# A change to a kernel

A Trainium2 kernel in raw Bass. Each change is traced through the code before it is run; then its result is given, and at the end why.

## The inputs

From the reference program:

~~~python
D_MODEL = 1024
BATCH = 1
SEQ = 512
DEPTH = 2
GRID_W = 64
CTX_LEN = 256
N_MIXERS = 2
GLA_HEADS = 4
GLA_DK = D_MODEL // 2
GLA_DV = D_MODEL
GLA_DK_HEAD = GLA_DK // GLA_HEADS
GLA_DV_HEAD = GLA_DV // GLA_HEADS
GLA_LOW_RANK = 16
GLA_GATE_NORM = 16.0
GLA_CHUNK = 64
ROPE_BASE = 10000.0
NA_HEADS = 16
NA_HEAD_DIM = D_MODEL // NA_HEADS
NA_KH = 8
NA_KW = 16
D_FF = 2816
CONV_W = 3
EPS = 1e-6
MLA_HEADS = 8
QK_NOPE_DIM = 64
QK_ROPE_DIM = 32
QK_HEAD_DIM = QK_NOPE_DIM + QK_ROPE_DIM
V_HEAD_DIM = 64
Q_LORA_RANK = 384
KV_LORA_RANK = 256
ROPE_THETA = 10000.0
Q_BLOCK = 128
RWKV_HEAD_DIM = 64
RWKV_HEADS = 4
RWKV_WIDTH = RWKV_HEADS * RWKV_HEAD_DIM
DECAY_LORA = 64
AAA_LORA = 64
GATE_LORA = 128
MV_LORA = 32
GN_EPS = 64e-5
CONV_WIDTH = 256
CONV_K = 3
D_FF_2 = 4 * D_MODEL
N_BRANCH = 3
NORM_EPS = 1e-6
GATE_COLS = N_BRANCH * D_MODEL
MLA_COLS = Q_LORA_RANK + KV_LORA_RANK + QK_ROPE_DIM
RWKV_COLS = 3 * RWKV_WIDTH + DECAY_LORA + AAA_LORA + GATE_LORA
def setup_inputs(seed=0):
    out = dict(first_inputs(seed))
    for name, value in second_inputs(seed + 1).items():
        if name != "x":
            out[name + "_2"] = value
    return out
def setup_inputs(seed=0):
    import zlib
    import numpy as np
    out = dict(_drawn_inputs(seed))
    spreads = {}
    factors = {'norm1_g': 4.235,
     'norm2_g': 4.04,
     'ffn_conv_b': 6.329,
     'gla_a_b': 3.822,
     'gla_norm_g': 7.955,
     'na_rpb': 8.0,
     'mla_q_a_norm_2': 8.0,
     'mla_kv_a_norm_2': 6.423,
     'mla_q_norm_2': 8.0,
     'mla_k_norm_2': 8.0,
     'rwkv_w2_2': 5.763,
     'rwkv_a0_2': 4.202,
     'rwkv_k_k_2': 2.858,
     'rwkv_k_a_2': 2.706,
     'rwkv_ln_w_2': 3.156,
     'rwkv_ln_b_2': 8.0,
     'rwkv_v_mu_2': 3.514,
     'rwkv_v0_2': 7.405}
    for name, (base, spread) in spreads.items():
        noise = np.random.default_rng([zlib.crc32(name.encode()), seed]).standard_normal(out[name].shape)
        drawn = base * np.exp(spread * noise) if base else spread * noise
        out[name] = __import__('jax').numpy.asarray(drawn.astype(out[name].dtype))
    for name, factor in factors.items():
        out[name] = (out[name] * factor).astype(out[name].dtype)
    return out
~~~

## The kernel

This version passes the check below. Parts that the changes do not touch are left out, as marked.

~~~python
import itertools
import numpy as np
import concourse.bass as bass
import concourse.mybir as mybir
F32 = mybir.dt.float32
I32 = mybir.dt.int32
FR = mybir.dt.float32r
ALU = mybir.AluOpType
ACT = mybir.ActivationFunctionType
AX = mybir.AxisListType
D = 1024
TL, TC = 512, 256
TA = TL + TC
NEG = -1e30
HG = 4
CH = 128
# ... lines 17 to 28 left out
    at, out = 0, {}
# ... lines 30 to 37 left out
    at, out = 0, {}
# ... lines 39 to 42 left out
def bc(ap, axis, n):
    dims = [list(x) for x in ap.ap]
    dims.insert(axis, [0, n])
    return bass.AP(ap.tensor, ap.offset, dims)
# ... lines 47 to 52 left out
    def at(self, *key):
        if not key or key[0] is None:
            return None, 0
        if not self.sem:
            return None, 0
        return self.sem[key[0]], self.count[key]
# ... lines 59 to 64 left out
    def then_inc(self, sem, by):
        return self
class Port:
# ... lines 68 to 82 left out
    def wait_ge(self, sem, n):
        if sem is None or n <= self.seen.get(sem.name, 0):
            return
        self.seen[sem.name] = n
        if self.eng is not None:
            self.eng.wait_ge(sem, n)
# ... lines 89 to 97 left out
    def mm(self, o, l, r, start, stop):
        return self.eng.matmul(o, lhsT=l, rhs=r, start=start, stop=stop) if self.eng else Nothing()
# ... lines 100 to 103 left out
    def f(self, o, i, func, bias=0.0, scale=1.0, total=None):
        self.behind()
        return self.eng.activation(o, i, func, bias=bias, scale=scale, accum_out=total) if self.eng else Nothing()
    def tt(self, o, a, b, op):
        self.behind()
        return self.eng.tensor_tensor(o, a, b, op) if self.eng else Nothing()
    def ts(self, o, a, s1, s2, op0, op1):
        self.behind()
        if self.eng is None:
            return Nothing()
        return self.eng.tensor_scalar(o, a, s1, s2, op0, op1) if s2 is not None else self.eng.tensor_scalar(o, a, s1, None, op0)
    def stt(self, o, a, s, b, op0, op1):
        self.behind()
        return self.eng.scalar_tensor_tensor(out=o, in0=a, scalar=s, in1=b, op0=op0, op1=op1) if self.eng else Nothing()
# ... lines 118 to 123 left out
    def recip(self, o, i):
        self.behind()
        return self.eng.reciprocal(o, i) if self.eng else Nothing()
# ... lines 127 to 150 left out
        self.ev, self.PS, self.ids, self.size, self.freed, self.i = ev, PS, ids, size, freed, 0
# ... lines 152 to 155 left out
        before = []
# ... lines 157 to 161 left out
def program(nc, T, out, ctx):
    ev = Events()
    at = ev.at
# ... lines 165 to 171 left out
    Xt = ctx.enter_context(nc.sbuf_tensor("Xt", [128, 8 * TA], F32))
    SV = ctx.enter_context(nc.sbuf_tensor("SV", [128, NV], F32))
    MODt = ctx.enter_context(nc.sbuf_tensor("MODt", [128, 2 * 96], F32))
    AT = ctx.enter_context(nc.sbuf_tensor("AT", [128, 4 * 16], F32))
    KC = ctx.enter_context(nc.sbuf_tensor("KC", [128, 128 * 3], F32))
# ... lines 177 to 179 left out
    NBt = ctx.enter_context(nc.sbuf_tensor("NBt", [128, 2 * TA + 2 * TL], F32))
# ... lines 181 to 187 left out
    scr = ctx.enter_context(nc.sbuf_tensor("scr", [128, SCR], F32))
    def one_pass(name, o, n):
        return nc.alloc_sbuf_tensor_at(name, [128, n], FR, offset=at_ + 4 * o)
    FF = [one_pass("ffn_h", 0, 16 * TA), one_pass("ffn_g", 16 * TA, 16 * TA), one_pass("ffn_w", 32 * TA, 4 * 2048)]
    GF = [one_pass(n, 8 * TA + o, m) for n, o, m in (("mrg_m", 16 * TL, 8 * TL), ("mrg_n", 8 * TL, 8 * TL))]
    PF = [one_pass("mix_h", 16 * TA, 8 * TA), one_pass("mix_l", 8 * TA, 8 * TA)]
    NF = [one_pass("na_h", 0, 8 * TA), one_pass("na_l", 8 * TA + 4096, 8 * TA), one_pass("na_w", 8 * TA + 10240, 6144)]
# ... lines 195 to 197 left out
    X = Xt[:, :].rearrange("p (k t) -> p k t", k=8)
    H = Ht[:, :].rearrange("p (k t) -> p k t", k=8)
    ident, ones, bd64 = KC[:, 0:128], KC[:, 128:256], KC[:, 256:384]
    acc, rstd = NBt[:, 0:TA], NBt[:, TA:2 * TA]
    sqt = [NBt[:, 2 * TA + i * TL:2 * TA + i * TL + TL] for i in range(2)]
    MOD = [MODt[:, 96 * i:96 * i + 96].rearrange("p (n s) -> p n s", s=2) for i in range(2)]
# ... lines 204 to 207 left out
    LAT, CTX, LOW = (TC, TL), (0, TC), (0, TL)
    def like(x, o):
        return x if len(o.shape) == 2 else x.rearrange("p (a b) -> p a b", a=o.shape[1])
    def V(name, j=0, n=1):
        o, _ = VS[name]
        return SV[:, o + j:o + j + n]
# ... lines 214 to 224 left out
    def psum(*key):
        b, size = ev.bank.get(key, (0, 1))
        return PS[:, 512 * b:512 * (b + size)]
    def stream(sp, key, freed, parts):
        i = turn["slot"] % NSLOT
        turn["slot"] += 1
        before = turn["used"].get(i)
# ... lines 232 to 236 left out
        for W, k0, nk, c0, cw in parts:
            v = ring[:, o:o + nk * cw].rearrange("p (k c) -> p k c", k=nk)
            src = W[k0 * 128:(k0 + nk) * 128, c0:c0 + cw].rearrange("(k p) c -> p k c", p=128)
# ... lines 240 to 242 left out
    def loaded(*key):
        return at(f"w{ev.slot.get(key, 0)}_in", *key)
    def slot(key, *parts):
        o, got = ev.slot.get(key, 0) * SLOT, []
        for nk, cw in parts:
# ... lines 248 to 250 left out
    def raw(key, n):
        o = ev.slot.get(key, 0) * SLOT
        return ring[:, o:o + n]
# ... lines 254 to 256 left out
    class Split:
        def __init__(self, name, specs, at_, n, done, size=SLOT):
# ... lines 259 to 270 left out
        def act(self, act, upto):
            for j in range(self.made["act"], min(upto, len(self.specs))):
                W, k0, nk, c0, cw = self.specs[j]
                act.wait_ge(*loaded(self.name, j))
                if j >= self.n:
                    act.wait_ge(*at(*self.done(j - self.n)))
                act.f(self.view(j, 0), raw((self.name, j), nk * cw), ACT.Copy).then_inc(*act.up("w_hi", self.name, j))
                self.made["act"] = j + 1
        def dve(self, dve, upto):
            for j in range(self.made["dve"], min(upto, len(self.specs))):
                W, k0, nk, c0, cw = self.specs[j]
                dve.wait_ge(*at("w_hi", self.name, j))
# ... lines 283 to 289 stand in the diff
        for t in range(nt):
            for s in range(len(segs)):
                o[t, s], before = ring_.take(*freed(t, s))
# ... lines 293 to 311 stand in the diff
    def square_act(act, st, n, s, seg, z):
        t0, tn = seg
        if n == 0:
            act.f(acc[:, t0:t0 + tn], X[:, n, t0:t0 + tn], ACT.Square, scale=1 / 32).then_inc(*act.up("sq", st, n, s))
        else:
            act.f(sqt[z][:, 0:tn], X[:, n, t0:t0 + tn], ACT.Square, scale=1 / 32).then_inc(*act.up("sq", st, n, s))
    def square_add(e, name, st, n, s, seg, z):
        t0, tn = seg
        e.wait_ge(*at("sq", st, n, s))
        e.tt(acc[:, t0:t0 + tn], acc[:, t0:t0 + tn], sqt[z][:, 0:tn], ALU.add).then_inc(*e.up(name, st, n, s))
    def chunked(z, n):
        return z[:, 0:128 * n].rearrange("p (c t) -> p c t", c=n)
    def rs_at(seg):
        return rs8[:, seg[0] // 128:(seg[0] + seg[1]) // 128]
    def sums_pe(pe, o, src, n):
        for c in range(n):
            t = pe.mm(o[:, 2 * c:2 * c + 2], src[:, 128 * c:128 * c + 128], ones[:, 0:2], True, True)
        return t
    def sums_of(o, n):
        return o[:, 0:2 * n].rearrange("p (c w) -> p c w", w=2)[:, :, 0]
    def rstd_pe(pe, rg, st, segs, names):
        for s, (t0, tn) in enumerate(segs):
            o, before = rg.take("rs_v", st, s, 0)
            emptied(pe, before)
            pe.wait_ge(*at("ones"))
            pe.wait_ge(*at(names[s], st, 7, s))
            sums_pe(pe, o, acc[:, t0:t0 + tn], tn // 128).then_inc(*pe.up("rs_full", st, s))
    def rows_pe(pe, rg, st, segs):
        for s, (t0, tn) in enumerate(segs):
            o, before = rg.take("nx", st, 7, s)
            emptied(pe, before)
            pe.wait_ge(*at("rs_v", st, s, 2))
            pe.mm(o[:, 0:tn], ones, rstd[:, t0:t0 + tn], True, True).then_inc(*pe.up("rs_full", st, s, "row"))
    def rstd_dve(dve, st, segs):
        for s, seg in enumerate(segs):
# ... lines 347 to 350 left out
        for s, seg in enumerate(segs):
# ... lines 352 to 354 left out
    def rstd_act(act, st, segs):
        for s, seg in enumerate(segs):
            act.wait_ge(*at("rs_v", st, s, 1))
            act.f(rs_at(seg), rs_at(seg), ACT.Sqrt).then_inc(*act.up("rstd", st, s))
    def rstd_of(st, s, tn):
        return psum("nx", st, 7, s)[:, 0:tn]
    def norm_dve(dve, st, segs, gain, shift, lo):
        late, z = [], 0
        def low():
            k, s, y = late.pop(0)
            hi_, lo_ = lo(k, *segs[s])
            y = like(y, lo_)
            hi_ = hi_ if len(hi_.shape) == len(lo_.shape) else like(hi_, lo_)
# ... lines 368 to 372 left out
        for k in range(8):
            for s, (t0, tn) in enumerate(segs):
# ... lines 375 to 377 left out
                dve.stt(y, X[:, k, t0:t0 + tn], gain(k, s), rstd_of(st, s, tn), ALU.mult,
                        ALU.mult).then_inc(*dve.up("nx", st, k, s))
# ... lines 380 to 384 left out
    def norm_act(act, st, segs, shift, hi):
        z = 0
        for k in range(8):
            for s, (t0, tn) in enumerate(segs):
                act.wait_ge(*at("nx", st, k, s))
                o, y = hi(k, t0, tn)[0], sqt[z % 2][:, 0:tn]
                y = like(y, o)
                z += 1
                if shift is not None:
# ... lines 394 to 399 stand in the diff
    def ada_sp(sp, i, g0, g1):
        for g in range(g0, g1):
            for half in range(2):
                stream(sp, ("ada", i, g, half), ("ada_pe", "ada_full", i, g, half), [(T["ada_w"][i], 4 * half, 4, g * 512, 512)])
            for _ in range(6):
                yield
    def ada_pe(pe, rg, i, g0, g1):
        for g in range(g0, g1):
# ... lines 408 to 410 left out
            for half in range(2):
                v, = slot(("ada", i, g, half), (4, 512))
                pe.wait_ge(*loaded("ada", i, g, half))
# ... lines 414 to 457 left out
    O = ga(8 * TA).rearrange("p (k t) -> p k t", k=8)
# ... lines 459 to 463 left out
    QK = [ga(2 * TA).rearrange("p (w t) -> p w t", w=2) for _ in range(2)]
# ... lines 465 to 476 left out
    S = [[ga(256), ga(256)], [ga(256), ga(256)]]
# ... lines 478 to 482 left out
    LC = (LAT, CTX)
# ... lines 484 to 522 left out
    def gla_plan():
        steps, got = gla_steps(), []
        for n, lane_a, lane_b in G_SEGS:
# ... lines 526 to 531 left out
            for m, c in enumerate(front):
# ... lines 533 to 540 left out
                na = 0
# ... lines 542 to 586 left out
    def gla_sp(sp):
# ... lines 588 to 592 left out
        W = T["gla_w_in"][0]
# ... lines 594 to 624 left out
        for half in range(2):
            load_mod(0, half)
        run(gla_run(lambda k: idles(LEV + 2), lambda k: idles(6), lambda h: idles(3), lambda h: tile("qk", h, 22), lambda h: tile("v", h, 13),
                    lambda h: idles(22), lambda h: idles(3), lambda h: idles(14), lambda h: tile("finish", h, 23), mods))
    def gla_pe(pe):
        rg = banks(range(8))
# ... lines 631 to 635 left out
        for s, (t0, tn) in enumerate(LC):
# ... lines 637 to 692 left out
        def ready(h):
            for _ in range(3):
                yield
# ... lines 696 to 855 left out
        for part, _ in enumerate(gla_run(levels, chunks, inputs, qk, v, gates, ready, back, finish, mods)):
# ... lines 857 to 868 left out
        gain, shift = ada_gain(0, 0, [0, 1])
# ... lines 870 to 937 left out
        def ready(h):
            for _ in range(3):
                yield
# ... lines 941 to 1024 left out
        gain, shift = ada_gain(0, 0, [0, 1])
# ... lines 1026 to 1030 left out
        for s, (t0, tn) in enumerate(LC):
# ... lines 1032 to 1077 left out
        def ready(h):
            dve.wait_ge(*at("decay_exp", "kde", h, 1))
            dve.wait_ge(*at("gla_made", "g_in", h, 1, 1))
            dve.tt(kd(h, 1), QK[h % 2][:, 1, :], kd(h, 1), ALU.mult).then_inc(*dve.up("decay", "kd", h, 1))
            for _ in range(3):
                yield
# ... lines 1084 to 1216 left out
    def gla_pool(pool):
        for n in range(1, 8):
            square_add(pool, "ss_p", "g", n, 1, CTX, 1)
        def qk(h):
# ... lines 1221 to 1238 left out
        def ready(h):
# ... lines 1240 to 1252 left out
        def levels(k):
            h, seg = g_items[k]
            qk = QK[h % 2]
# ... lines 1256 to 1278 left out
    FW = 32 * TA + 4 * SLOT - 8 * TA
    fac = [scr[:, FW + z * TA:FW + z * TA + TA] for z in range(2)]
    f_col = [0, 1]
    def ffn_groups(i):
        got = [("out", 0, 2 * n, 8) for n in range(4)]
        for f0, nf in FCUTS:
# ... lines 1285 to 1291 left out
        for what, f0, n, nk in ffn_groups(i):
# ... lines 1293 to 1301 left out
    def ffn_segs(i):
        return (LAT, CTX) if i == 0 else (LAT,)
# ... lines 1304 to 1317 left out
    Hs = lambda k, t0, tn: ff_at(FF[0], k, t0, tn)
    Gs = lambda k, t0, tn: ff_at(FF[1], k, t0, tn)
    def freed_by(i, j, what, f0, n):
        st = f"f{i}"
        if what in ("out", "down"):
            return lambda t, s: ("x", st, what, f0, n + t, s)
        if what == "gate":
            return lambda t, s: ("cv", st, f0 + n + t, s)
        return lambda t, s: ("gv", st, f0 + n + t, s)
    def ffn_sp(sp, i):
# ... lines 1328 to 1347 stand in the diff
        split.act(act, 1)
        for k in range(8):
# ... lines 1350 to 1396 stand in the diff
                squares(j, what, f0, n, "na" if i == 0 else "fin")
        if i:
            m_in_act(act, 0, 1)
        act.end(st)
    def j_down(i, f0):
        return [j for j, g in enumerate(ffn_groups(i)) if g[0] == "down" and g[1] < f0][-1]
    def j_value(i):
        return [j for j, g in enumerate(ffn_groups(i)) if g[0] == "value"][-1]
    def ffn_dve(dve, i):
        st, segs, split = f"f{i}", ffn_segs(i), ffn_split(i)
        dve.after("gla" if i == 0 else "na")
        split.dve(dve, 1)
        for k in range(8):
            for s, (t0, tn) in enumerate(segs):
                hi, lo = mix_at(i, k, t0, tn)
                dve.wait_ge(*at("mix_hi", i, k, s))
# ... lines 1413 to 1455 stand in the diff
    naa = Arena()
    NO = naa(8 * TL).rearrange("p (k t) -> p k t", k=8)
# ... lines 1458 to 1460 left out
    VX = [naa(9 * 128).rearrange("p (c e) -> p c e", c=9) for _ in range(2)]
    Pm = [naa(1024).rearrange("p (h t) -> p h t", h=2) for _ in range(2)]
# ... lines 1463 to 1468 stand in the diff
    NKEY = (0, 64, 192, 256)
    V_AT = [TC + 128 * c for c in range(4)] + [TC + 64 + 128 * c for c in range(3)] + [0, 128]
# ... lines 1471 to 1476 stand in the diff
        for it, (tl, m) in enumerate(na_work):
            if m == 0:
                bg = project(tl + 1)
            spread(it)
# ... lines 1481 to 1494 left out
    def na_sp(sp):
        W = T["na_w_qkv"][0]
        todo = [(p, tl) for tl in range(8) for p in ("qk", "v")]
# ... lines 1498 to 1509 left out
        def scores(it):
            if it < 3:
                sp.after("f0")
            else:
                sp.wait_ge(*at("na_max", "n_mx", it - 3, 1))
            sp.dma(nbias[it % 3], T["na_bias"][it]).then_inc(*sp.up(f"ld_bias{it % 3}", it))
# ... lines 1516 to 1523 stand in the diff
        def three(o, wh, wl, c, k):
            pe.mm(o, wh[:, k, :], nhh[:, k, c], k == 0, False)
            pe.mm(o, wh[:, k, :], nhl[:, k, c], False, False)
            return pe.mm(o, wl[:, k, :], nhh[:, k, c], False, k == 7)
        def product(tl, name, full, wh, wl, t0, tn, per, between=None):
            o, before = cur["rg"].take("na_made", *name)
            emptied(pe, before)
            for k in range(8):
                pe.wait_ge(*at("nl", "na", k, int(t0 == 0)))
                t = three(o[:, 0:tn], wh, wl, slice(t0, t0 + tn), k)
                if k == 7:
                    t.then_inc(*pe.up("na_in_full", *full))
# ... lines 1536 to 1539 left out
        def turned(tl, groups):
            pe.wait_ge(*at("na_made", "n_vt", tl, 1))
            for g in groups:
                o, before = cur["rg"].take("na_made", "n_vx", tl, g)
                emptied(pe, before)
                for c in range(3):
# ... lines 1546 to 1555 stand in the diff
                return
            pe.wait_ge(*at("na_lo", "qk", tl))
# ... lines 1558 to 1564 stand in the diff
        def scores(it):
            tl, m = na_work[it]
            u = tl % 2
# ... lines 1568 to 1571 left out
            pe.wait_ge(*at("na_made", "n_in", tl, 2))
# ... lines 1573 to 1585 left out
        def values(it):
# ... lines 1587 to 1592 left out
            pe.wait_ge(*at("na_made", "n_vx", tl, 2))
# ... lines 1594 to 1598 left out
        pe.end("na")
    def na_act(act):
        act.after("f0")
# ... lines 1602 to 1613 stand in the diff
            if tl:
                act.wait_ge(*at("na_in_full", "nvx_full", tl - 1, 2))
            act.f(VT[:, t0:t0 + tn], psum("na_made", "n_vt", tl, s)[:, 0:tn], ACT.Copy).then_inc(*act.up("na_made", "n_vt", tl, s))
        def turned(tl, groups):
            for g in groups:
                act.wait_ge(*at("na_in_full", "nvx_full", tl, g))
                if tl >= 2:
                    act.wait_ge(*at("no_full", 4 * (tl - 2) + 3))
# ... lines 1622 to 1628 stand in the diff
                turned(tl - 1, (0, 1))
            if tl == 8:
                yield
                turned(tl - 1, (2,))
                yield
                return
            for (what, j, (t0, tn)), n in zip(NQK, (4, 4, 2)):
# ... lines 1636 to 1640 left out
                act.wait_ge(*at("na_in_full", "n_full", tl, j))
                if tl >= 2:
                    act.wait_ge(*at("ns_full", 4 * (tl - 2) + 3))
                act.f(QT[tl % 2] if what == "q" else KTt[tl % 2][:, t0:t0 + tn], psum("na_made", "n_in", tl, j)[:, 0:tn], ACT.Copy,
                      scale=64 ** -0.5 if what == "q" else 1.0).then_inc(*act.up("na_made", "n_in", tl, j))
# ... lines 1646 to 1651 left out
        def scores(it):
# ... lines 1653 to 1657 left out
            for hf in range(2):
                act.f(Pm[z][:, hf, :], o[:, 512 * hf:512 * hf + 512], ACT.Exp, bias=nst[z][:, 2 + hf:3 + hf],
                      total=nst[z][:, 4 + hf:5 + hf]).then_inc(*(act.up("n_ex", it) if hf else act.up("n_ex")))
        na_turns(project, idle, scores, idle, idle, ahead=True)
# ... lines 1662 to 1669 stand in the diff
            dve.wait_ge(*at("ns_full", it))
            dve.wait_ge(*at(f"ld_bias{it % 3}", it))
# ... lines 1672 to 1674 left out
            dve.ts(nst[z][:, 2:4], nst[z][:, 0:2], -1.0, None, ALU.mult, None).then_inc(*dve.up("na_max", "n_mx", it, 2))
        def spread(it):
            z = it % 2
            dve.wait_ge(*at("n_ex", it))
            dve.recip(nst[z][:, 4:6], nst[z][:, 4:6]).then_inc(*dve.up("n_sc"))
            for hf in range(2):
                dve.ts(Pm[z][:, hf, :], Pm[z][:, hf, :], nst[z][:, 4 + hf:5 + hf], None, ALU.mult, None).then_inc(*dve.up("n_sc", it, hf))
# ... lines 1682 to 1694 left out
    def na_parts(k, t0, tn):
        return [by_cols(z[:, k, t0:t0 + tn]) if t0 else z[:, k, t0:t0 + tn] for z in (nhh, nhl)]
    def na_pool(pool):
        pool.after("f0")
        def split_pool(p, tl):
            o, n = (0, 2048) if p == "qk" else (4096, 1024)
            hi, lo = NF[2][:, o:o + n], NF[2][:, o + n:o + 2 * n]
            pool.wait_ge(*at("na_hi", p, tl))
            for c in range(0, n, 512):
# ... lines 1704 to 1714 stand in the diff
            yield from idles(5)
        na_turns(project, idle, idle, idle, idle)
        pool.end("na")
    r_sum, q_sum = acc[:, TC:TA], rstd[:, TC:TA]
    def final_pe(pe):
        rg = banks(range(4, 8))
        for j, (x, name) in enumerate(((r_sum, ("ss_p", "fin", 7, 0)), (q_sum, ("ssg", 7)))):
# ... lines 1722 to 1724 left out
            sums_pe(pe, o, x, 4).then_inc(*pe.up("fin_full", j))
        for j, x in enumerate((r_sum, q_sum)):
# ... lines 1727 to 1729 left out
            pe.mm(o, ones, x, True, True).then_inc(*pe.up("fin_full", j, "row"))
    def final_dve(dve):
# ... lines 1732 to 1744 left out
        for k in range(9):
# ... lines 1746 to 1749 left out
            if k:
                hi, lo = h2_at(k - 1)
# ... lines 1752 to 1779 left out
    def tile_pe(pe, l, o, n, key, turns):
        wl, wh = halved(n, *key)
        pe.wait_ge(*at("t_lo", *key))
        for k in range(8):
            hi, lo = h2_at(k)
# ... lines 1785 to 1815 left out
    sa.at = a_at
# ... lines 1817 to 1836 left out
    def mla_turns(front, pair, spread, scores, flip, values, side, ahead=False):
# ... lines 1838 to 1862 left out
    def mla_sp(sp, l):
        W = T["w_in"][l]
        for j, (k0, nk) in enumerate(M_CUT):
            stream(sp, ("m_in", l, j), ("mla_in_full", "mi_k", l, j) if j < 2 else ("mla_in_full", "mi_full", l, M_ORDER[-1]), [(W, k0, nk, 3072, 672)])
        cv = lambda j: stream(sp, ("cv", l, j), ("cv_full", l, j), [(W, 0, 8, 4768 + 128 * j, 128)])
# ... lines 1868 to 1919 left out
    def merge_dve(dve, l, gate, first, early=0, behind=0):
# ... lines 1921 to 1942 left out
        rg = banks(range(8))
# ... lines 1944 to 2059 left out
            def take(self, *key):
                return cur["side"].take(*key)
# ... lines 2062 to 2065 left out
                for t in tile_pe(pe, l, o, 1024, ("cv", l, j), True):
# ... lines 2067 to 2078 left out
        k0, nk = M_CUT[j]
        o = ev.slot.get(("m_in", l, j), 0) * SLOT
        return [z.rearrange("p (k c) -> p k c", k=nk) for z in (ringr[:, o:o + 672 * nk], m_hi_at(l, j))]
    def m_in_act(act, l, j):
        act.wait_ge(*loaded("m_in", l, j))
        act.wait_ge(*(at(*last_up(0)) if l else at("pr_full", "f1", j_value(1), 1, 0)))
        act.f(m_hi_at(l, j), raw(("m_in", l, j), 672 * M_CUT[j][1]), ACT.Copy).then_inc(*act.up("t_hi", "m_in", l, j))
    def m_in_pool(pool, l, j):
        wl, wh = m_in_parts(l, j)
        nk = M_CUT[j][1]
# ... lines 2089 to 2179 left out
        src = a
        for cc in (c1, c2, c3):
# ... lines 2182 to 2257 left out
        def spread(it):
            z = it % 2
            dve.wait_ge(*at("m_ex", l, it))
            dve.recip(mst[z][:, 4:6], mst[z][:, 4:6]).then_inc(*dve.up("m_dg"))
            if it >= 2:
                dve.wait_ge(*at("mt_full", l, it - 2))
            dve.tt(mdg[z], bc(ident, 1, 2), bc(mst[z][:, 4:6], 2, 128), ALU.mult).then_inc(*dve.up("m_dg", l, it))
# ... lines 2265 to 2319 left out
    ra.at = s_base + 8 * TL
    C = ra(8 * 513).rearrange("p (k t) -> p k t", k=8)
# ... lines 2322 to 2333 left out
    bon, cc, Dm = C[:, 0:2, 0:TL], C[:, 2:4, 0:TL], C[:, 4:6, 0:TL]
# ... lines 2335 to 2347 left out
    LL, LT = w4(sk), w4(lt)
# ... lines 2349 to 2352 left out
    M = C[:, 7, 0:128].rearrange("p (k v) -> p k v", k=2)
# ... lines 2354 to 2386 left out
        rg = banks(range(8))
# ... lines 2388 to 2572 left out
        rg = turn["rg8"] = banks(range(8))
# ... lines 2574 to 2578 left out
        o, before = rg.take("rw_normed", "yv", l, 0)
# ... lines 2580 to 2841 left out
    row = acc[:, 0:TL]
# ... lines 2843 to 2851 left out
        specs = []
        for what, q, n in q_groups():
# ... lines 2854 to 2862 left out
        return ("pr_full", f"q{l}", q_groups().index(("up", 3, 3)), 1, 0)
    def tail_sp(sp, l):
        split = q_split(l)
# ... lines 2866 to 2873 left out
        rg, split = turn["rg8"], q_split(l)
        for j, (what, q, n) in enumerate(q_groups()):
# ... lines 2876 to 2898 left out
        split = turn["q_split"]
        act.wait_ge(*at("rw_normed", "yv", l, 1))
        act.f(y_r, y_r, ACT.Sqrt).then_inc(*act.up("rw_made", "yv_rs", l))
        for j, (what, q, n) in enumerate(q_groups()):
# ... lines 2903 to 2934 left out
        split = turn["q_split"]
# ... lines 2936 to 2944 left out
        for j, (what, q, n) in enumerate(q_groups()):
# ... lines 2946 to 2978 left out
        for st2 in (f"p{l}", "a1")[:2 - l]:
# ... lines 2980 to 3057 left out
        turn.update(freed={}, slot=0, used={})
# ... lines 3059 to 3101 left out
    half = 64
# ... lines 3103 to 3119 left out
    st, le = i[:, None] < i[None, :], i[:, None] <= i[None, :]
    put("rw_m", np.concatenate([st, le, st, le], 1))
    lo = i[:, None] > i[None, :]
# ... lines 3123 to 3169 left out
        first = np.clip(q // 8 - 8, 0, 48)
# ... lines 3171 to 3198 left out
~~~

## The check

Each version is built for the chip and then run in the instruction-level simulator with its race detector on. The run must end, and the outputs must be finite and agree with the reference within bounds. A version can fail by a data race, a semaphore race, a deadlock, NaN or inf, wrong values, a read of memory that it has not written, or a refusal by the build. The simulator fills memory that was never written with NaN and refuses most reads of bytes that still belong to an earlier tile. The race detector takes semaphore waits and drains, with what follows from them, as order. Queue order serves between TensorE's matmuls and transposes, except in the row-tile case below; on another engine it does not order a compute instruction's write after an earlier compute instruction's read, whatever the distance. It also counts as data races, when nothing orders them, two engines on one PSUM bank and 32-partition quadrant, reads included; two matmuls from different row tiles of one tiling mode into one bank and quadrant; and two Pool instructions in which different Q7 cores both read or both write the same 16 partitions, the cores being counted from each operand's start partition. A wait on an engine's compute instruction covers its earlier compute instructions. Most reads of SBUF or PSUM bytes last written under another tensor's name are refused, padding included.

## Change 1, to the kernel above

~~~diff
--- before.py
+++ after.py
@@ -283,7 +283,7 @@
                 dve.tt(self.view(j, 1), raw((self.name, j), nk * cw), self.view(j, 0).bitcast(F32),
                        ALU.subtract).then_inc(*dve.up("w_lo", self.name, j))
                 self.made["dve"] = j + 1
-    def products(pe, ring_, split, j, nk, segs, src, ready, full, freed, half=None):
+    def products(pe, ring_, split, j, nk, segs, src, ready, full, freed, half=None, apart=None):
         wh, wl = split.tiles(j)
         nt = wh.shape[2] // 128
         o = {}
@@ -293,19 +293,29 @@
                 for x in before:
                     pe.wait_ge(*at(*x))
         pe.wait_ge(*at("w_lo", split.name, j))
-        for k in range(nk):
-            if half and 2 * k == nk:
-                half()
-            for t in range(nt):
-                c = slice(128 * t, 128 * t + 128)
-                for s, (t0, tn) in enumerate(segs):
-                    hi, lo = src(k, t0, tn)
-                    pe.wait_ge(*at(*ready(k, s)))
-                    pe.mm(o[t, s][:, 0:tn], wh[:, k, c], hi, k == 0, False)
-                    pe.mm(like(o[t, s][:, 0:tn], lo), wh[:, k, c], lo, False, False)
-                    i = pe.mm(o[t, s][:, 0:tn], wl[:, k, c], hi, False, k == nk - 1)
-                    if k == nk - 1:
-                        i.then_inc(*pe.up("pr_full", *full(t, s)))
+        def step(k, t, s):
+            c, (t0, tn) = slice(128 * t, 128 * t + 128), segs[s]
+            hi, lo = src(k, t0, tn)
+            pe.wait_ge(*at(*ready(k, s)))
+            pe.mm(o[t, s][:, 0:tn], wh[:, k, c], hi, k == 0, False)
+            pe.mm(like(o[t, s][:, 0:tn], lo), wh[:, k, c], lo, False, False)
+            i = pe.mm(o[t, s][:, 0:tn], wl[:, k, c], hi, False, k == nk - 1)
+            if k == nk - 1:
+                i.then_inc(*pe.up("pr_full", *full(t, s)))
+        if apart is None:
+            for k in range(nk):
+                if half and 2 * k == nk:
+                    half()
+                for t in range(nt):
+                    for s in range(len(segs)):
+                        step(k, t, s)
+            return
+        for s in range(len(segs)):
+            for k in range(nk):
+                if (s, k) in apart:
+                    apart[s, k]()
+                for t in range(nt):
+                    step(k, t, s)
     def emptied(pe, before):
         for x in before:
             pe.wait_ge(*at(*x))
@@ -394,6 +404,64 @@
                     act.f(o, y, ACT.Identity, bias=shift(k, s)).then_inc(*act.up("nh", st, k, s))
                 else:
                     act.f(o, y, ACT.Copy).then_inc(*act.up("nh", st, k, s))
+    def sums_seg(pe, rg, st, s, name):
+        t0, tn = LC[s]
+        o, before = rg.take("rs_v", st, s, 0)
+        emptied(pe, before)
+        pe.wait_ge(*at("ones"))
+        pe.wait_ge(*at(name, st, 7, s))
+        sums_pe(pe, o, acc[:, t0:t0 + tn], tn // 128).then_inc(*pe.up("rs_full", st, s))
+    def rows_seg(pe, rg, st, s):
+        t0, tn = LC[s]
+        o, before = rg.take("nx", st, 7, s)
+        emptied(pe, before)
+        pe.wait_ge(*at("rs_v", st, s, 2))
+        pe.mm(o[:, 0:tn], ones, rstd[:, t0:t0 + tn], True, True).then_inc(*pe.up("rs_full", st, s, "row"))
+    N_ORDER = [(k, 0) for k in range(8)] + [(k, 1) for k in range(8)]
+    def norm2_dve(dve, st, gain, shift, lo):
+        late = []
+        def low():
+            k, s, y = late.pop(0)
+            hi_, lo_ = lo(k, *LC[s])
+            y = like(y, lo_)
+            dve.wait_ge(*at("nh", st, k, s))
+            dve.stt(lo_, y, shift(k, s), hi_.bitcast(F32), ALU.add, ALU.subtract).then_inc(*dve.up("nl", st, k, s))
+        def root(s):
+            n = LC[s][1] // 128
+            dve.wait_ge(*at("rs_full", st, s))
+            dve.ts(rs_at(LC[s]), sums_of(psum("rs_v", st, s, 0), n), 1e-6, None, ALU.add, None).then_inc(*dve.up("rs_v", st, s, 0))
+            dve.recip(rs_at(LC[s]), rs_at(LC[s])).then_inc(*dve.up("rs_v", st, s, 1))
+        def spread(s):
+            t0, tn = LC[s]
+            dve.wait_ge(*at("rstd", st, s))
+            dve.tt(chunked(rstd[:, t0:], tn // 128), bc(ident, 1, tn // 128), bc(rs_at(LC[s]), 2, 128), ALU.mult).then_inc(*dve.up("rs_v", st, s, 2))
+        root(0)
+        spread(0)
+        for z, (k, s) in enumerate(N_ORDER):
+            t0, tn = LC[s]
+            if (k, s) == (2, 0):
+                root(1)
+            elif (k, s) == (4, 0):
+                spread(1)
+            if z < 2:
+                dve.wait_ge(*at("ss_p", st, 6 + z, 1))
+            dve.wait_ge(*at("rs_full", st, s, "row"))
+            y = sqt[z % 2][:, 0:tn]
+            dve.stt(y, X[:, k, t0:t0 + tn], gain(k, s), rstd_of(st, s, tn), ALU.mult, ALU.mult).then_inc(*dve.up("nx", st, k, s))
+            if late:
+                low()
+            late.append((k, s, y))
+        low()
+    def norm2_act(act, st, shift, hi):
+        rstd_act(act, st, LC[0:1])
+        for z, (k, s) in enumerate(N_ORDER):
+            t0, tn = LC[s]
+            if (k, s) == (2, 0):
+                act.wait_ge(*at("rs_v", st, 1, 1))
+                act.f(rs_at(CTX), rs_at(CTX), ACT.Sqrt).then_inc(*act.up("rstd", st, 1))
+            act.wait_ge(*at("nx", st, k, s))
+            o = hi(k, t0, tn)[0]
+            act.f(o, like(sqt[z % 2][:, 0:tn], o), ACT.Identity, bias=shift(k, s)).then_inc(*act.up("nh", st, k, s))
     def ada_gain(i, half, col):
         return (lambda k, s: GN[2 * i + half][:, k, col[s]:col[s] + 1],
                 lambda k, s: MOD[i][:, 24 * half + k, col[s]:col[s] + 1])
@@ -1328,20 +1396,38 @@
         split = ffn_split(i)
         for j in range(len(split.specs)):
             split.load(sp, j)
+    def ffn_ends(i, what, f0, n):
+        return i == 0 and n == 6 and (what == "out" or what == "down" and f0 == 16)
+    def ffn_parts(i, what, f0, n):
+        segs = range(len(ffn_segs(i)))
+        if i == 0 and what == "gate" and f0 + n == 0 or ffn_ends(i, what, f0, n):
+            return [(t, s) for s in segs for t in range(2)]
+        return [(t, s) for t in range(2) for s in segs]
+    SQ = [(n, s) for n in range(1, 6) for s in range(2)] + [(6, 0), (7, 0), (6, 1), (7, 1)]
+    def sq_added(i, st, n, s):
+        return "ss_v" if i == 0 and (n, s) == (7, 0) else "ss_p", st, n, s
     def ffn_pe(pe, i):
         st, segs, rg, split = f"f{i}", ffn_segs(i), banks(range(8)), ffn_split(i)
         for j, (what, f0, n, nk) in enumerate(ffn_groups(i)):
+            apart = None
             if what == "gate" and f0 + n == 0:
-                rstd_pe(pe, rg, st, segs, ("ss_p", "ss_p"))
-                rows_pe(pe, rg, st, segs)
+                if i:
+                    rstd_pe(pe, rg, st, segs, ("ss_p", "ss_p"))
+                    rows_pe(pe, rg, st, segs)
+                else:
+                    sums_seg(pe, rg, st, 0, "ss_v")
+                    rows_seg(pe, rg, st, 0)
+                    sums_seg(pe, rg, st, 1, "ss_p")
+                    apart = {(0, 5): lambda: rows_seg(pe, rg, st, 1)}
+            elif ffn_ends(i, what, f0, n):
+                apart = {}
             src, ready = {"out": (lambda k, t0, tn: mix_at(i, k, t0, tn), lambda k, s: ("mix_lo", i, k, s)),
                           "down": (Gs, lambda k, s: ("g_lo", st, f0 + k, s))}.get(
                               what, (Hs, lambda k, s: ("nl", st, k, s)))
-            products(pe, rg, split, j, nk, segs, src, ready, lambda t, s: (st, j, t, s), freed_by(i, j, what, f0, n))
+            products(pe, rg, split, j, nk, segs, src, ready, lambda t, s: (st, j, t, s), freed_by(i, j, what, f0, n), apart=apart)
         pe.end(st)
     def x_squares(i, n, s):
-        m = (n - 1) * len(ffn_segs(i)) + s
-        return m % 2
+        return (n - 1 if i else SQ.index((n, s))) % 2
     def ffn_act(act, i):
         st, segs, split = f"f{i}", ffn_segs(i), ffn_split(i)
         act.after("gla" if i == 0 else "na")
@@ -1350,47 +1436,54 @@
             for s, (t0, tn) in enumerate(segs):
                 act.f(mix_at(i, k, t0, tn)[0], o_at(i, k, t0, tn), ACT.Copy).then_inc(*act.up("mix_hi", i, k, s))
         def squares(j, what, f0, n, st2):
-            for t in range(2):
-                for s, seg in enumerate(segs):
-                    act.wait_ge(*at("x", st, what, f0, n + t, s))
-                    k, z = n + t, x_squares(i, n + t, s)
-                    if st2 == "fin":
-                        c = rstd[:, seg[0]:seg[0] + seg[1]] if k == 0 else sqt[0]
-                        if k >= 2:
-                            act.wait_ge(*at("ssg", k - 1))
-                        act.f(c, X[:, k, seg[0]:seg[0] + seg[1]], ACT.Square, scale=V("final_g", k)).then_inc(*act.up("sqg", k))
-                        if k >= 2:
-                            act.wait_ge(*at("ss_p", st2, k - 1, s))
-                        square_act(act, st2, k, s, seg, 1)
-                        continue
-                    m = (k - 1) * len(segs) + s - 2
-                    if m >= 0:
-                        act.wait_ge(*at("ss_p", st2, m // len(segs) + 1, m % len(segs)))
-                    square_act(act, st2, k, s, seg, z)
+            for t, s in ffn_parts(i, what, f0, n):
+                seg, k = segs[s], n + t
+                act.wait_ge(*at("x", st, what, f0, k, s))
+                if st2 == "fin":
+                    c = rstd[:, seg[0]:seg[0] + seg[1]] if k == 0 else sqt[0]
+                    if k >= 2:
+                        act.wait_ge(*at("ssg", k - 1))
+                    act.f(c, X[:, k, seg[0]:seg[0] + seg[1]], ACT.Square, scale=V("final_g", k)).then_inc(*act.up("sqg", k))
+                    if k >= 2:
+                        act.wait_ge(*at("ss_p", st2, k - 1, s))
+                    square_act(act, st2, k, s, seg, 1)
+                    continue
+                if i and k > 2:
+                    act.wait_ge(*at("ss_p", st2, k - 2, s))
+                elif not i and k and SQ.index((k, s)) >= 2:
+                    act.wait_ge(*at(*sq_added(i, st2, *SQ[SQ.index((k, s)) - 2])))
+                square_act(act, st2, k, s, seg, x_squares(i, k, s) if k else 0)
         for j, (what, f0, n, nk) in enumerate(ffn_groups(i)):
             if what == "gate" and f0 + n == 0:
-                rstd_act(act, st, segs)
-                norm_act(act, st, segs, ada_gain(i, 1, f_col)[1], Hs)
-            if i and j == len(split.specs) - 3:
-                m_in_act(act, 0, 0)
+                if i:
+                    rstd_act(act, st, segs)
+                    norm_act(act, st, segs, ada_gain(i, 1, f_col)[1], Hs)
+                else:
+                    norm2_act(act, st, ada_gain(i, 1, f_col)[1], Hs)
+            if j == len(split.specs) - 3:
+                if i:
+                    m_in_act(act, 0, 0)
+                else:
+                    na_first_act(act, "qk")
+            elif j == len(split.specs) - 2 and i == 0:
+                na_first_act(act, "v")
             split.act(act, j + 2)
-            for t in range(2):
-                for s, (t0, tn) in enumerate(segs):
-                    f = f0 + n + t
-                    c = fac[f % 2][:, t0:t0 + tn]
-                    if what == "gate":
-                        act.wait_ge(*at("pr_full", st, j, t, s))
-                        if f >= 2:
-                            act.wait_ge(*at("g_lo", st, f - 2, s))
-                        act.f(c, psum(*freed_by(i, j, what, f0, n)(t, s))[:, 0:tn], ACT.Identity, bias=V(f"conv_b{i}", f),
-                              scale=V(f"conv_w{i}_1", f)).then_inc(*act.up("cc", st, f, s))
-                        act.wait_ge(*at("cv", st, f, s))
-                        act.f(c, c, ACT.Silu).then_inc(*act.up("gs", st, f, s))
-                    elif what == "value":
-                        act.wait_ge(*at("gv", st, f, s))
-                        if f0:
-                            act.wait_ge(*at("pr_full", st, j_down(i, f0), 1, len(segs) - 1))
-                        act.f(Gs(n + t, t0, tn)[0], c, ACT.Copy).then_inc(*act.up("g_hi", st, f, s))
+            for t, s in ffn_parts(i, what, f0, n):
+                f, (t0, tn) = f0 + n + t, segs[s]
+                c = fac[f % 2][:, t0:t0 + tn]
+                if what == "gate":
+                    act.wait_ge(*at("pr_full", st, j, t, s))
+                    if f >= 2:
+                        act.wait_ge(*at("g_lo", st, f - 2, s))
+                    act.f(c, psum(*freed_by(i, j, what, f0, n)(t, s))[:, 0:tn], ACT.Identity, bias=V(f"conv_b{i}", f),
+                          scale=V(f"conv_w{i}_1", f)).then_inc(*act.up("cc", st, f, s))
+                    act.wait_ge(*at("cv", st, f, s))
+                    act.f(c, c, ACT.Silu).then_inc(*act.up("gs", st, f, s))
+                elif what == "value":
+                    act.wait_ge(*at("gv", st, f, s))
+                    if f0:
+                        act.wait_ge(*at("pr_full", st, j_down(i, f0), 1, len(segs) - 1))
+                    act.f(Gs(n + t, t0, tn)[0], c, ACT.Copy).then_inc(*act.up("g_hi", st, f, s))
             if what == "out":
                 squares(j, what, f0, n, st)
             elif what == "down" and f0 == 16:
@@ -1413,43 +1506,51 @@
                 dve.tt(lo, o_at(i, k, t0, tn), hi.bitcast(F32), ALU.subtract).then_inc(*dve.up("mix_lo", i, k, s))
         for j, (what, f0, n, nk) in enumerate(ffn_groups(i)):
             if what == "gate" and f0 + n == 0:
-                rstd_dve(dve, st, segs)
-                norm_dve(dve, st, segs, *ada_gain(i, 1, f_col), Hs)
+                if i:
+                    rstd_dve(dve, st, segs)
+                    norm_dve(dve, st, segs, *ada_gain(i, 1, f_col), Hs)
+                else:
+                    norm2_dve(dve, st, *ada_gain(i, 1, f_col), Hs)
             split.dve(dve, j + 2)
-            for t in range(2):
-                for s, (t0, tn) in enumerate(segs):
-                    f = f0 + n + t
-                    c, o = fac[f % 2][:, t0:t0 + tn], psum(*freed_by(i, j, what, f0, n)(t, s))[:, 0:tn]
-                    dve.wait_ge(*at("pr_full", st, j, t, s))
-                    if what == "gate":
-                        dve.wait_ge(*at("cc", st, f, s))
-                        dve.stt(c[:, 1:tn], o[:, 0:tn - 1], V(f"conv_w{i}_0", f), c[:, 1:tn], ALU.mult, ALU.add).then_inc(*dve.up("cv"))
-                        dve.stt(c[:, 0:tn - 1], o[:, 1:tn], V(f"conv_w{i}_2", f), c[:, 0:tn - 1], ALU.mult,
-                                ALU.add).then_inc(*dve.up("cv", st, f, s))
-                    elif what == "value":
-                        hi, lo = Gs(n + t, t0, tn)
-                        dve.wait_ge(*at("gs", st, f, s))
-                        dve.tt(c, c, o, ALU.mult).then_inc(*dve.up("gv", st, f, s))
-                        dve.wait_ge(*at("g_hi", st, f, s))
-                        dve.tt(lo, c, hi.bitcast(F32), ALU.subtract).then_inc(*dve.up("g_lo", st, f, s))
-                    else:
-                        k, x = n + t, X[:, n + t, t0:t0 + tn]
-                        gate = MOD[i][:, (16 if what == "out" else 40) + k, f_col[s]:f_col[s] + 1]
-                        dve.stt(x, o, gate, x, ALU.mult, ALU.add).then_inc(*dve.up("x", st, what, f0, k, s))
-                        if what == "down" and f0 == 16 and i:
-                            for m in (k - 1,) * (k > 1) + (k,) * (k == 7):
-                                c = rstd[:, t0:t0 + tn]
-                                dve.wait_ge(*at("sqg", m))
-                                dve.tt(c, c, sqt[0], ALU.add).then_inc(*dve.up("ssg", m))
+            for t, s in ffn_parts(i, what, f0, n):
+                f, (t0, tn) = f0 + n + t, segs[s]
+                c, o = fac[f % 2][:, t0:t0 + tn], psum(*freed_by(i, j, what, f0, n)(t, s))[:, 0:tn]
+                dve.wait_ge(*at("pr_full", st, j, t, s))
+                if what == "gate":
+                    dve.wait_ge(*at("cc", st, f, s))
+                    dve.stt(c[:, 1:tn], o[:, 0:tn - 1], V(f"conv_w{i}_0", f), c[:, 1:tn], ALU.mult, ALU.add).then_inc(*dve.up("cv"))
+                    dve.stt(c[:, 0:tn - 1], o[:, 1:tn], V(f"conv_w{i}_2", f), c[:, 0:tn - 1], ALU.mult,
+                            ALU.add).then_inc(*dve.up("cv", st, f, s))
+                elif what == "value":
+                    hi, lo = Gs(n + t, t0, tn)
+                    dve.wait_ge(*at("gs", st, f, s))
+                    dve.tt(c, c, o, ALU.mult).then_inc(*dve.up("gv", st, f, s))
+                    dve.wait_ge(*at("g_hi", st, f, s))
+                    dve.tt(lo, c, hi.bitcast(F32), ALU.subtract).then_inc(*dve.up("g_lo", st, f, s))
+                else:
+                    k, x = n + t, X[:, n + t, t0:t0 + tn]
+                    gate = MOD[i][:, (16 if what == "out" else 40) + k, f_col[s]:f_col[s] + 1]
+                    dve.stt(x, o, gate, x, ALU.mult, ALU.add).then_inc(*dve.up("x", st, what, f0, k, s))
+                    if what == "down" and f0 == 16 and i:
+                        for m in (k - 1,) * (k > 1) + (k,) * (k == 7):
+                            c = rstd[:, t0:t0 + tn]
+                            dve.wait_ge(*at("sqg", m))
+                            dve.tt(c, c, sqt[0], ALU.add).then_inc(*dve.up("ssg", m))
+            if ffn_ends(i, what, f0, n):
+                st2 = st if what == "out" else "na"
+                dve.wait_ge(*at("ss_p", st2, 6, 0))
+                square_add(dve, "ss_v", st2, 7, 0, LAT, x_squares(0, 7, 0))
         dve.end(st)
     def ffn_pool(pool, i):
         st, segs = f"f{i}", ffn_segs(i)
         for st2 in (st, "na" if i == 0 else "fin"):
-            for n in range(1, 8):
+            for n, s in SQ if i == 0 else [(n, 0) for n in range(1, 8)]:
                 if st2 == "fin" and n == 3:
                     m_in_pool(pool, 0, 0)
-                for s, seg in enumerate(segs):
-                    square_add(pool, "ss_p", st2, n, s, seg, 1 if st2 == "fin" else x_squares(i, n, s))
+                elif st2 == "na" and s == 0 and n in (3, 5):
+                    na_first_pool(pool, "qk" if n == 3 else "v")
+                if i or (n, s) != (7, 0):
+                    square_add(pool, "ss_p", st2, n, s, segs[s], 1 if st2 == "fin" else x_squares(i, n, s))
         if i:
             m_in_pool(pool, 0, 1)
         pool.end(st)
@@ -1463,6 +1564,7 @@
     PT = [naa(1024).rearrange("p (h c t) -> p h c t", h=2, c=4) for _ in range(2)]
     nst = [naa(6) for _ in range(2)]
     VT = naa(TA)
+    NA0 = {"qk": one_pass("na_w0", 8 * TA, 4096), "v": one_pass("na_v0", 8 * TA + 26624, 2048)}
     nhh, nhl = (z[:, :].rearrange("p (k t) -> p k t", k=8) for z in NF[:2])
     na_work = [(tl, m) for tl in range(8) for m in range(4)]
     NQK = (("q", 0, LAT), ("k", 1, LAT), ("k", 2, CTX))
@@ -1471,6 +1573,19 @@
     NV_OF = ((0, 1, 7, 8), (4, 5, 7, 8), (5, 6, 7, 8), (2, 3, 7, 8))
     by_rows = lambda z: z.rearrange("p (r c) -> p r c", r=8)
     by_cols = lambda z: z.rearrange("p (c r) -> p r c", r=8)
+    def na_first_act(act, p):
+        n = NA0[p].shape[1] // 2
+        act.wait_ge(*loaded("na" + p, 0))
+        act.wait_ge(*(at("pr_full", "f0", j_value(0), 1, 1) if p == "qk" else at("g_lo", "f0", 21, 1)))
+        act.f(NA0[p][:, 0:n], raw(("na" + p, 0), n), ACT.Copy).then_inc(*act.up("na_hi", p, 0))
+    def na_first_pool(pool, p):
+        n = NA0[p].shape[1] // 2
+        hi, lo = NA0[p][:, 0:n], NA0[p][:, n:2 * n]
+        pool.wait_ge(*at("na_hi", p, 0))
+        for c in range(0, n, 512):
+            cs = slice(c, c + 512)
+            pool.tt(lo[:, cs], raw(("na" + p, 0), n)[:, cs], hi[:, cs].bitcast(F32), ALU.subtract).then_inc(
+                *(pool.up("na_lo") if c + 512 < n else pool.up("na_lo", p, 0)))
     def na_turns(project, spread, scores, flip, values, ahead=False):
         run(project(0))
         scores(0)
@@ -1516,8 +1631,9 @@
         na_turns(project, idle, scores, idle, idle)
     def na_pe(pe):
         rg = banks(range(8))
-        rstd_pe(pe, rg, "na", LC, ("ss_p", "ss_p"))
-        rows_pe(pe, rg, "na", LC)
+        sums_seg(pe, rg, "na", 0, "ss_v")
+        rows_seg(pe, rg, "na", 0)
+        sums_seg(pe, rg, "na", 1, "ss_p")
         s_ring, o_ring = banks([0, 2], 2), banks([6])
         cur = {"rg": rg}
         w8 = lambda o, n: NF[2][:, o:o + n].rearrange("p (k c) -> p k c", k=8)
@@ -1546,10 +1662,34 @@
                     v = V_AT[3 * g + c]
                     t = pe.tr(o[:, c * 128:c * 128 + 128], VT[:, v:v + 128], ident)
                 t.then_inc(*pe.up("na_in_full", "nvx_full", tl, g))
+        def first():
+            part = lambda p, o: NA0[p][:, o:o + 1024].rearrange("p (k c) -> p k c", k=8)
+            wts = {"q": (part("qk", 0), part("qk", 2048)), "k": (part("qk", 1024), part("qk", 3072)), "v": (part("v", 0), part("v", 1024))}
+            for p in ("qk", "v"):
+                pe.wait_ge(*at("na_lo", p, 0))
+            for s, (t0, tn) in enumerate(LC):
+                todo = [("k", ("n_in", 0, 1 + s), ("n_full", 0, 1 + s)), ("v", ("n_vt", 0, s), ("nv_full", 0, s))]
+                if s == 0:
+                    todo.insert(0, ("q", ("n_in", 0, 0), ("n_full", 0, 0)))
+                o = {}
+                for what, name, full in todo:
+                    o[what], before = rg.take("na_made", *name)
+                    emptied(pe, before)
+                for k in range(8):
+                    if (k, s) == (5, 0):
+                        rows_seg(pe, rg, "na", 1)
+                    pe.wait_ge(*at("nl", "na", k, s))
+                    for what, name, full in todo:
+                        t = three(o[what][:, 0:tn], *wts[what], slice(t0, t0 + tn), k)
+                        if k == 7:
+                            t.then_inc(*pe.up("na_in_full", *full))
         def project(tl):
-            if tl:
-                turned(tl - 1, (0, 1))
-                yield
+            if tl == 0:
+                first()
+                yield
+                return
+            turned(tl - 1, (0, 1))
+            yield
             if tl == 8:
                 turned(tl - 1, (2,))
                 yield
@@ -1558,7 +1698,7 @@
             for (what, j, (t0, tn)), per in zip(NQK, (2, 2, 4)):
                 o_ = 0 if what == "q" else 1024
                 yield from product(tl, ("n_in", tl, j), ("n_full", tl, j), w8(o_, 1024), w8(2048 + o_, 1024), t0, tn, per,
-                                   (lambda: turned(tl - 1, (2,))) if tl and what == "q" else None)
+                                   (lambda: turned(tl - 1, (2,))) if what == "q" else None)
             pe.wait_ge(*at("na_lo", "v", tl))
             for s, (t0, tn) in enumerate(LC):
                 yield from product(tl, ("n_vt", tl, s), ("nv_full", tl, s), w8(4096, 1024), w8(5120, 1024), t0, tn, (2, 8)[s])
@@ -1602,12 +1742,10 @@
         def split_act(p, tl):
             o, n = (0, 2048) if p == "qk" else (4096, 1024)
             act.wait_ge(*loaded("na" + p, tl))
-            if tl:
+            if tl > 1:
                 act.wait_ge(*(at("na_in_full", "n_full", tl - 1, 2) if p == "qk" else at("na_in_full", "nv_full", tl - 1, 1)))
             act.f(NF[2][:, o:o + n], raw(("na" + p, tl), n), ACT.Copy).then_inc(*act.up("na_hi", p, tl))
-        rstd_act(act, "na", LC)
-        split_act("qk", 0)
-        norm_act(act, "na", LC, ada_gain(1, 0, f_col)[1], na_parts)
+        norm2_act(act, "na", ada_gain(1, 0, f_col)[1], na_parts)
         def values_in(tl, s):
             t0, tn = LC[s]
             act.wait_ge(*at("na_in_full", "nv_full", tl, s))
@@ -1622,7 +1760,7 @@
                 act.f(VX[tl % 2][:, 3 * g:3 * g + 3, :], psum("na_made", "n_vx", tl, g)[:, 0:384].rearrange("p (c e) -> p c e", c=3),
                       ACT.Copy).then_inc(*act.up("na_made", "n_vx", tl, g))
         def project(tl):
-            if tl < 8:
+            if 0 < tl < 8:
                 split_act("v", tl)
             if tl:
                 yield
@@ -1662,8 +1800,7 @@
         act.end("na")
     def na_dve(dve):
         dve.after("f0")
-        rstd_dve(dve, "na", LC)
-        norm_dve(dve, "na", LC, *ada_gain(1, 0, f_col), na_parts)
+        norm2_dve(dve, "na", *ada_gain(1, 0, f_col), na_parts)
         def scores(it):
             z = it % 2
             o = psum("n_pt", it, 1)
@@ -1704,11 +1841,11 @@
                 cs = slice(c, c + 512)
                 pool.tt(lo[:, cs], raw(("na" + p, tl), n)[:, cs], hi[:, cs].bitcast(F32), ALU.subtract).then_inc(
                     *(pool.up("na_lo") if c + 512 < n else pool.up("na_lo", p, tl)))
-        split_pool("qk", 0)
         def project(tl):
             if tl == 8:
                 return
-            split_pool("v", tl)
+            if tl:
+                split_pool("v", tl)
             yield from idles(11)
             if tl < 7:
                 split_pool("qk", tl + 1)
~~~

### Trace

1. The hunks, in order.
- `products` gains `apart`: segment-major matmuls, with callbacks.
- `sums_seg`, `rows_seg`, `norm2_dve`, `norm2_act` are new: all LAT k before CTX k, over `acc`, `rstd`, `rs8`, `sqt`; semaphores `rs_full`, `rs_v`, `rstd`, `nx`, `nh`, `nl`.
- `ffn_parts`, `SQ`, `sq_added`, `ffn_ends` reorder f0's ends; DVE takes square (7,0) under `ss_v`.
- ACT, DVE and Pool FFN loops follow; `na_first_act/pool` move the tl=0 weight split into f0.
- `NA0`: `na_w0` at 8*TA (4096 words), `na_v0` at 8*TA+26624 (2048 words).
- `na_pe` gains `first()`; tl=0 splits leave the na loops.

2. `products`. With `apart is None` the loop is the old k, t, s nest. With `apart`, each `o[t, s]` still gets start at k==0 and stop at nk-1. The accumulators are separate takes, so another chain's start cannot clear their bits. `pr_full` comes in order (0,0),(1,0),(0,1),(1,1). `ffn_parts` gives ACT and DVE that same order for gate 0 and for the n==6 ends. The last increment remains (1,1), so a wait naming that key still covers the group.

3. Squares. `SQ` indices: (1,0)=0, (1,1)=1, ..., (5,1)=9, (6,0)=10, (7,0)=11, (6,1)=12, (7,1)=13; buffer is index mod 2. ACT's issue in the n=6 group is (6,0),(7,0),(6,1),(7,1), which matches. Each waits for the add two back: (6,1) for Pool's (6,0), (7,1) for `ss_v` (7,0), the first trip (1,0) for nothing. Is `SQ.index((0, s))` ever evaluated? `elif not i and k and` and `if k else 0` shield it. For i=1, `k > 2` waits for k-2, equal to the old m=k-3 arithmetic.

4. Can DVE's add race Pool's on `acc`? DVE waits `ss_p, st2, 6, 0`, then `sq` 7,0. Pool's later (6,1),(7,1) touch CTX columns only. DVE issues its add after all four `x` parts, and Pool has no wait of its own on it, while ACT's (7,1) waits for it and DVE needs only the earlier `ss_p` 6,0 and `sq` 7,0. No cycle. `sums_seg` 0 waits `ss_v` 7 and `sums_seg` 1 waits `ss_p` 7,1, each the last add of its segment.

5. Norm order. PE: sums 0, row 0 (needs `rs_v` 0,2), sums 1, products, row 1 before k=5. DVE: root(0), spread(0), then stt (0,0),(1,0), root(1) at (2,0), spread(1) at (4,0). ACT: Sqrt LAT, nh (0,0),(1,0), Sqrt CTX once `rs_v` 1,1 arrives. PE at (0,5) needs spread(1), which needs only sums 1 and ACT's Sqrt, both issued earlier. DVE needs row 1 first at z=8, and PE reaches it after `nl` 4,0, made after stt (5,0). Nothing circles.

6. `sqt` in the norm. At z=0 DVE overwrites `sqt[0]`, last read by Pool's (6,1): `ss_p` 6,1 is waited. At z=1, `sqt[1]` was last read by (7,1): `ss_p` 7,1 is waited. Later, low(z-2) waits for `nh` and precedes stt(z), so ACT's read is covered; the DVE read-then-write passes through `self.behind()`, whose body is left out but which every such DVE call invokes. Last trip: the final `low()` drains the remaining entry.

7. Does `norm2_dve` lack the `like(hi_, lo_)` of `norm_dve`? It passes `hi_.bitcast(F32)` directly. `Hs` and `Gs` share `ff_at`, and `dve.tt(lo, c, hi.bitcast(F32), ...)` already pairs Gs's hi and lo with a 2-D `c`. `na_parts` builds both with one expression. Ranks agree, so the suspicion goes away.

8. PSUM takes in f0's gate 0: rs0, nx0, rs1, four products, nx1, eight in total over eight banks. Earlier occupants are out groups, whose `x` events DVE has passed before the norm. In na: rs0, nx0, rs1, q, k, v, nx1, k CTX, then v CTX wraps to rs0's bank, freed by `rs_v` 0,0. ACT drains these after its norm and PE waits on no drain by ACT within `first()`.

9. `na_w0`. Words 6144..10240 from the base, inside `ffn_h` (0..12288). ACT waits `pr_full` of the last value group, (1,1), the last matmul reading H. Pool writes the low half after `na_hi`. Later the na norm writes `na_h` 0..6144 and `na_l` 10240..16384, on either side. NO presumably occupies the hole, but its values follow `first()` through scores.

10. `na_v0`. Words 32768..34816; `ffn_w` ends at 24576+8192=32768. If SLOT is 2048, `fac` is 32768..34304. ACT waits `g_lo` f0 21,1, DVE's last fac read, which waits for ACT's own g_hi read. Can the na arena clash? Its exact offsets are left out (lines 1458-1460). Pm, PT and nst are only written after scores, which PE issues after `first()`. Only VT is written mid-`first()`: its LAT half, after `nv_full` 0,0, while v weights are still read for CTX. The printed lines do not place VT inside 32768..34816, so no fault follows.

11. Load order. ACT at len-3 waits for `loaded("naqk", 0)` before splitting spec len-2. The slot needed is that of an earlier spec; with at least three slots it is already split. The f1 tail uses the same position for `m_in_act`, again ahead of `split.act`. `na_sp`'s `sp.after("f0")` appears in `scores`, which `na_turns` runs after `project(0)`. Pool's qk turn comes at (3,0), and ACT issued `na_hi` before squares 3. No cycle seen.

12. Weights in `first()`: q hi 0, lo 2048; k hi 1024, lo 3072; v hi 0, lo 1024. This agrees with the halves in `na_first_pool`, 2048 words for `na_w0` and 1024 for `na_v0`. `split_act("qk", 1)` drops its wait, but tl=0 no longer reads NF[2], and `act.after("f0")` covers the f0 buffers beneath. Pool and ACT touch only SBUF and legal operands here; the Trainium skill's rule that GpSimd cannot reach PSUM is respected.

13. Forecast: the riskiest new accesses are the two `NA0` buffers written inside f0. They are closed by `at("pr_full", "f0", j_value(0), 1, 1)` and `at("g_lo", "f0", 21, 1)`. The unplaced VT and the left-out SP order remain as residual doubt. A pass is expected.

Verdict before the run: it passes the check (chance of passing: 79 in 100).

### Result

The version passed the check. It also gave the right result on a Trainium2 chip.

## Why change 1 passed

A near version failed with a data race:

~~~text
RaceCondition: Single-core race (core 0)
WRITE(NBt) without proper synchronization with prior op READ(NBt) which is Pool instruction #128, but this WRITE is only synchronized with Pool instructions through #127.
Prior Instruction I-33497 :  PL TensorTensor wait:S[ss_p]>=18 out=[dt.float32@NBt_set:[[2560, 128], [1, 256]]] in=[dt.float32@NBt_set:[[2560, 128], [1, 256]], dt.float32@NBt_set+1536:[[2560, 128], [1, 256]]] op=AluOpType.add  update:S[ss_p]++1
[cut]
~~~

From that version to this one:

~~~diff
--- before.py
+++ after.py
@@ -444,4 +444,6 @@
             elif (k, s) == (4, 0):
                 spread(1)
+            if z < 2:
+                dve.wait_ge(*at("ss_p", st, 6 + z, 1))
             dve.wait_ge(*at("rs_full", st, s, "row"))
             y = sqt[z % 2][:, 0:tn]
~~~

The place where the near version broke was `norm2_dve`'s reuse of `sqt`. In the before version both segments' sums sat ahead of all norm work (`rstd_pe` loops over every segment), so both CTX adds were covered. Change 1 starts after `sums_seg(pe, rg, st, 0, "ss_v")`, which covers only LAT: through `ss_v` 7,0 and DVE's own wait on `ss_p` 6,0, Pool is known to be done only up to (6,0). Pool's (6,1) add from `sqt[0]` and (7,1) add from `sqt[1]` could, without a further wait, still be running when `dve.stt(y, ...)` writes those buffers.

The line that holds it is `dve.wait_ge(*at("ss_p", st, 6 + z, 1))` under `if z < 2`: `ss_p` 6,1 for z=0 and 7,1 for z=1.

The near version lacks exactly those two lines. Its message names Pool instruction #128, reading `NBt_set+1536` over 256 columns. That is 2*TA = 1536, so `sqt[0]` at CTX width. Synchronisation reaches only #127. The wait `S[ss_p]>=18` equals 7 adds under "g" plus 11 Pool adds of f0, so #128 is likely f0's (6,1), and the write likely `stt` (0,0). The rule comes from the message: the write was ordered only through #127, so one more Pool read was unordered.

The trace in hindsight. Step 6 decided it: it named both `sqt` buffers, their last Pool readers (6,1) and (7,1), and the wait that covers each, the place the near run hits.

Step 10 is false in "Only VT is written mid-`first()`". ACT also writes `QT[0]` and the LAT columns of `KTt[0]` after its norm, once `n_full` 0,0 and 0,1 have arrived, while PE can still have CTX products to do.

Steps 6 (`behind()`'s body), 7 (`ff_at`), 9 (NO's place), 10 (SLOT and the arena offsets) and 11 (slot count, SP order) rested on left-out lines. The result settles those doubts as far as this check and one chip run go. Step 13 ranked the `NA0` buffers as riskiest; the near run shows a race at `sqt` instead.

To carry over. When a norm is split so that one segment starts before the other's sums, check each scratch buffer it reuses for the other segment's last reader, and find a wait that covers that reader, not just the first segment's sum.
